# A change to a kernel

A Trainium2 kernel in raw Bass. Each change is traced through the code before it is run; then its result is given, and at the end why.

## The inputs

From the reference program:

~~~python
D_MODEL = 2048
BATCH = 1
SEQ = 256
DEPTH = 1
N_MIXERS = 2
N_META = 16
CONV_WIDTH = 31
HEAD_DIM = 64
N_HEADS = D_MODEL // HEAD_DIM
N_KV_HEADS = N_HEADS // 8
GROUP = N_HEADS // N_KV_HEADS
WINDOW = 128
BLOCK = 128
N_BUCKETS = 32
MAX_DISTANCE = 128
D_FF = ((8 * D_MODEL + 3 * 256 - 1) // (3 * 256)) * 256
QKV_WIDTH = (N_HEADS + 2 * N_KV_HEADS) * HEAD_DIM
RMS_EPS = 1e-6
LN_EPS = 1e-5
NEG_INF = -1e30
CHUNK = 64
CONV_WIDTH_2 = 1024
CONV_K = 3
SGU_WIDTH = 1024
SGU_HEADS = 8
SGU_HEAD_DIM = SGU_WIDTH // SGU_HEADS
SGU_BLOCK = 128
N_BRANCH = 2
IN_COLS = 3 * CONV_WIDTH_2 + 2 * SGU_WIDTH + N_BRANCH * D_MODEL
N_GROUPS = 4
EXPERTS_PER_GROUP = 4
N_EXPERTS = N_GROUPS * EXPERTS_PER_GROUP
TOP_K_INNER = 2
D_EXPERT = D_MODEL // 4
EPS = 1e-6
_drawn_inputs = setup_inputs
def setup_inputs(seed=0):
    out = dict(first_inputs(seed))
    for name, value in second_inputs(seed + 1).items():
        if name != "x":
            out[name + "_2"] = value
    return out
def setup_inputs(seed=0):
    import zlib
    import numpy as np
    out = dict(_drawn_inputs(seed))
    spreads = {}
    factors = {'norm_ffn_post': 3.191,
     'norm_mix_g_2': 3.529,
     'sgu_ln_g_2': 8.0,
     'sgu_ln_b_2': 29.941,
     'sgu_b_s_2': 6.987,
     'norm_ffn_g_2': 4.716,
     'b_router_group_2': 4.571,
     'b_router_expert_2': 64.0,
     'norm_final_g_2': 7.892}
    for name, (base, spread) in spreads.items():
        noise = np.random.default_rng([zlib.crc32(name.encode()), seed]).standard_normal(out[name].shape)
        drawn = base * np.exp(spread * noise) if base else spread * noise
        out[name] = jnp.asarray(drawn.astype(out[name].dtype))
    for name, factor in factors.items():
        out[name] = (out[name] * factor).astype(out[name].dtype)
    return out
~~~

## The kernel

This version passes the check below. Parts that the changes do not touch are left out, as marked.

~~~python
from contextlib import ExitStack, contextmanager
import concourse.bass as bass
from concourse import mybir
ALU = mybir.AluOpType
ACT = mybir.ActivationFunctionType
AX_X = mybir.AxisListType.X
F32 = mybir.dt.float32
F32R = mybir.dt.float32r
BF16 = mybir.dt.bfloat16
I32 = mybir.dt.int32
P = 128
PANEL = 2048
# ... lines 13 to 25 left out
    before = [t.k for t, _ in counted]
# ... lines 27 to 41 left out
):
# ... lines 43 to 48 left out
    NC = D // BANK
# ... lines 50 to 79 left out
    G = UP + 2 * CT
    MOE = G + KT
# ... lines 82 to 88 left out
    with ctx:
# ... lines 90 to 114 left out
        st = sb("st", [P, 96])
# ... lines 116 to 161 left out
        EPS_AT, LN_EPS_AT, WARM = 88, 89, 90
# ... lines 163 to 169 left out
        FIRST_ROWS, FIRST_TURN = (4, 5, 6, 7), (3, 1, 2, 4)
# ... lines 171 to 295 left out
        def _(sp):
# ... lines 297 to 312 left out
            def first_panel(s):
                m, g = divmod(s, 2)
                panel(0, s, columns(w_in, g * D + m * P), P, first=True)
            first_panel(0)
            first_panel(1)
# ... lines 318 to 323 left out
            first_panel(2)
            first_panel(3)
# ... lines 326 to 392 left out
            with sp.Fori(0, GROUPS) as g:
                job(g * JOB + MOE, g * PER)
# ... lines 395 to 397 left out
            with sp.If(extra > GROUPS):
                job(MOE + GROUPS * JOB, over * PER)
# ... lines 400 to 407 left out
        def _(pool):
# ... lines 409 to 413 left out
            pool.affine_select(out=ident[:, :], in_=ident[:, :], compare_op=ALU.not_equal, fill=1.0, base=0,
# ... lines 415 to 453 left out
            pool.affine_select(out=wsT[:, 0, :], in_=wsT[:, 0, :], compare_op=ALU.is_gt, fill=0.0, base=0,
# ... lines 455 to 472 left out
        def _(a):
            own = Tally(act_own)
            fn = nc.scalar.activation
            def hi(n, s):
                if not (isinstance(n, int) and n + s < 2):
                    a.wait_ge(mm_done, n + (s - 1))
                a.wait_ge(raw_in[s % RING], n * 4 + (16 * (s // RING) + 16))
                fn(whi[:, s % 2, :], raw[:, s % RING, :], ACT.Copy).then_inc(hi_ready, 1)
            def expert_hi(n, s):
                a.wait_ge(whi_used, n + (s - 1 - MOE))
                a.wait_ge(lo_ready, n + (s - 1 - B))
                a.wait_ge(raw_in[s % RING], n * 4 + (16 * (s // RING) + 16))
                fn(whi[:, s % 2, :], raw[:, s % RING, :], ACT.Copy).then_inc(hi_ready, 1)
            def root(src, dst, scale, eps):
                fn(dst, src, ACT.Sqrt, bias=eps, scale=scale).then_inc(root_ready, 1)
            def warm(q):
                fn(st[:, WARM + q:WARM + q + 1], st[:, EPS_AT:EPS_AT + 1], ACT.Sqrt)
# ... lines 490 to 504 left out
            root(st[:, SS:SS + 3], st[:, RT:RT + 3], 1.0 / D, st[:, EPS_AT:EPS_AT + 1])
            a.wait_ge(vec_ready, 1)
            for k in range(KT):
                if k == 2:
                    hi(0, 0)
                if k == 10:
                    hi(0, 1)
# ... lines 512 to 514 left out
            def a_group(g):
                for s in range(4):
# ... lines 517 to 519 left out
                    hi(g * 4, s + 2)
                    if s % 2:
                        fn(sgA[:, m, :], ps[:, 4 + s, 0:TM], ACT.Sigmoid,
# ... lines 523 to 545 left out
            def silu_tile(j, s):
                a.wait_ge(z_ready, j + (s + 1))
                a.wait_ge(u_ready, j + (s - 1 + 2))
                fn(sg[:, s % 2, :], xs[:, s % 2, :], ACT.Sigmoid).then_inc(zs_ready, 1)
# ... lines 550 to 565 left out
            def b_group(j, last=False):
                for s in range(4):
                    if not (last and s >= 2):
                        hi(j + B, s + 2)
# ... lines 570 to 577 left out
            def post(q, n):
                warm(q)
                for b in range(TOK * NC):
# ... lines 581 to 585 left out
                    if b in (NC, TOK * NC - 1):
                        u = b // NC - (b == NC)
                        a.wait_ge(var_ready, 3 + 2 * q + u + 1)
                        bias = st[:, BIAS2 + u:BIAS2 + u + 1] if q else st[:, EPS_AT:EPS_AT + 1]
                        root(st[:, SS + u:SS + u + 1], st[:, RT + u:RT + u + 1], 1.0 / D, bias)
                hi(n, 0)
# ... lines 592 to 594 left out
            def row_roots(q):
                a.wait_ge(ssq_ready, 2 + 10 * q + 10)
                for t in range(TOK):
                    root(st[:, SS + t:SS + t + 1], st[:, RT + t:RT + t + 1], 1.0 / D, st[:, EPS_AT:EPS_AT + 1])
            def pre(ssq_at, added):
                for t in range(TOK):
# ... lines 601 to 603 left out
                    root(st[:, SS + t:SS + t + 1], st[:, RT + t:RT + t + 1], 1.0 / D, st[:, EPS_AT:EPS_AT + 1])
            def turn(count, gain, bank, n, panels):
                for k in range(KT):
                    if k in panels:
                        hi(n, panels[k])
# ... lines 609 to 615 left out
            hi(C, 2)
# ... lines 617 to 621 left out
            def c_group(g, first=False):
                for s in range(4):
                    a.wait_ge(mm_done, g * 4 + (C + s + 1))
                    half(g * 4 + F_C, s, 4 + s)
                    if not (first and s == 0):
                        hi(g * 4 + C, s + 2)
                    if s % 2:
                        a.wait_ge(feat_free, g * 4 + (F_C + s + 4))
                        a.wait_ge(hid_ready, g * 2 + (s // 2 + 2 - 1))
                        fn(sg[:, s // 2, :], xs[:, s // 2, :], ACT.Sigmoid).then_inc(sig_c, 1)
# ... lines 632 to 634 left out
            def rows(n0, src, step, count, ready):
                def group(j, last=False):
                    for s in range(4):
                        if not (last and s >= 2):
                            hi(j + n0, s + 2)
# ... lines 640 to 652 left out
            for q in range(1, 8):
                hi(ZV, q + 2)
# ... lines 655 to 658 left out
            def v_sigmoids(bs):
                for b in bs:
                    a.wait_ge(varg, b + 1)
                    fn(vscr[:, b * BANK:(b + 1) * BANK], vscr[:, b * BANK:(b + 1) * BANK], ACT.Sigmoid).then_inc(vsig, 1)
            def halves(n0, f0, j, first=False):
                for s in range(4):
                    a.wait_ge(mm_done, j + (n0 + s + 1))
                    half(j + f0, s, 4 + s)
                    hi(j + n0, s + 2)
# ... lines 668 to 670 left out
            for t in range(TOK):
                a.wait_ge(var_ready, 7 + t + 1)
                fn(st[:, RT + t:RT + t + 1], st[:, MV + 2 * t + 1:MV + 2 * t + 2], ACT.Sqrt, bias=st[:, EPS_AT:EPS_AT + 1]).then_inc(root_ready, 1)
# ... lines 674 to 677 left out
            with a.Fori(0, (CT) // 4) as r:
                j = r * 4
                for s in range(4):
# ... lines 681 to 683 left out
                    hi(j + U, s + 2)
# ... lines 685 to 687 left out
                    fn(sg[:, s % 2, :], sg[:, s % 2, :], ACT.Sigmoid).then_inc(usig, 1)
            a.sem_inc(gate_ready, 2)
            def gt_group(j, last=False):
                for s in range(4):
# ... lines 692 to 695 left out
                    if not (last and s == 3):
                        hi(j + GT, s + 2)
                    fn(tile_of(tiles, j, s), xs[:, s % 2, :], ACT.Sigmoid).then_inc(gate_ready, 1)
# ... lines 699 to 702 left out
            for q in range(4):
# ... lines 704 to 708 left out
                if q == 1:
                    hi(UP, 1)
            with a.Fori(0, (2 * CT) // 4) as r:
                j = r * 4
                for s in range(4):
# ... lines 714 to 716 left out
                    hi(j + UP, s + 2)
# ... lines 718 to 720 left out
            def g_group(j, last=False):
                for s in range(4):
                    if not (last and s >= 2):
                        hi(j + G, s + 2)
# ... lines 725 to 734 left out
            def row_root(t):
                a.wait_ge(rsum_ready, t + 1)
                root(st[:, SS + t:SS + t + 1], st[:, RT + t:RT + t + 1], 1.0 / D, st[:, EPS_AT:EPS_AT + 1])
# ... lines 738 to 747 left out
            def token_hi(q):
                for t in range(TOK):
                    a.wait_ge(xn_ready, t * NC + q + 1)
                    a.wait_ge(rscale_ready, t + 1)
                    fn(tH[:, t, q * BANK:(q + 1) * BANK], tmp[:, t, q * BANK:(q + 1) * BANK], ACT.Copy,
                       scale=st[:, RS + t:RS + t + 1]).then_inc(thi_ready, 1)
# ... lines 754 to 757 left out
            def gathered_hi(count, q, bank=None):
                b = 3 - 2 * (q % 2) if bank is None else bank
                a.wait_ge(rows_turned, count + (q + 1))
                fn(xg[:, 0, 4 * q:4 * q + 4, :].rearrange("p k c -> p (k c)"), ps[:, b, :], ACT.Copy).then_inc(xg_hi, 1)
            def turned_hi(count, dst):
                a.wait_ge(hid_turned, count)
                fn(dst[:, 0, :, :].rearrange("p k c -> p (k c)"), ps[:, 2, :], ACT.Copy).then_inc(hT_hi, 1)
            def result_hi(count=None):
                for c in range(NC):
                    if count is not None and c < NC - 1:
                        a.wait_ge(y_full, count + c + 1)
                    elif count is not None:
                        a.wait_ge(mm_done, jobs * JOB + MOE)
                    fn(yh[:, 0, c * BANK:(c + 1) * BANK], ps[:, 4 + c, :], ACT.Copy).then_inc(y_hi, 1)
            def silu_gate(done):
                a.wait_ge(mm_done, done)
                fn(gsl, ps[:, 0, :], ACT.Sigmoid).then_inc(sig_g, 1)
            def job_rest(jb, n):
                a.wait_ge(slot_done, jb + 1)
                fn(SelT, ps[:, 3, 0:2 * P].rearrange("p (t c) -> p t c", t=TOK), ACT.Copy).then_inc(selT_ready, 1)
                fn(st[:, SLOTW:SLOTW + PER], ps[:, 3, 2 * P:2 * P + PER], ACT.Copy).then_inc(selT_ready, 1)
                def gate_up(n, s0, turn_at):
                    for q in range(6):
                        expert_hi(n, s0 + q)
                    turned_hi(turn_at, hT)
                    silu_gate(n + (s0 + 4))
                    expert_hi(n, s0 + 6)
                    expert_hi(n, s0 + 7)
                with a.Fori(0, PER - 2) as e:
                    gate_up(n + e * 12, 8, jb * PER + e + 1)
                    for r in range(4):
                        expert_hi(n + e * 12, 16 + r)
                gate_up(n, JOB - 16, jb * PER + PER - 1)
                expert_hi(n, JOB - 8)
                gathered(jb * 4 + 4, 0)
                expert_hi(n, JOB - 7)
                gathered(jb * 4 + 4, 1)
                expert_hi(n, JOB - 6)
                gathered_hi(jb * 4 + 4, 0)
                gathered(jb * 4 + 4, 2)
                expert_hi(n, JOB - 5)
                turned_hi(jb * PER + PER, hT_last)
                gathered_hi(jb * 4 + 4, 1)
                expert_hi(n, JOB - 4)
                gathered(jb * 4 + 4, 3)
                gathered_hi(jb * 4 + 4, 2)
                expert_hi(n, JOB - 3)
# ... lines 805 to 834 stand in the diff
            a.wait_ge(jobs_ready, 1)
            jobs = nc.scalar.value_load(sti[0:1, 0:1], min_val=GROUPS, max_val=GROUPS + 1)
            with a.Fori(1, jobs) as jb:
                n = jb * JOB + MOE
                hi(n, 0)
                hi(n, 1)
                result_hi()
                for q in range(2, 6):
                    expert_hi(n, q)
                silu_gate(n + 4)
                expert_hi(n, 6)
                expert_hi(n, 7)
                job_rest(jb, n)
            warm(5)
            result_hi(jobs * (NC - 1))
            for c in range(NC):
                for t in range(TOK):
                    a.wait_ge(fin_added, 2 * c + t + 1)
                    fn(raw[:, c, t * BANK:(t + 1) * BANK], h[:, t, c * BANK:(c + 1) * BANK], ACT.Square,
                       accum_out=st[:, SSQ + NC * t + c:SSQ + NC * t + c + 1]).then_inc(fin_sq, 1)
            a.wait_ge(fin_sum, 2)
            for t in range(TOK):
                root(st[:, SS + t:SS + t + 1], st[:, RT + t:RT + t + 1], 1.0 / D, st[:, EPS_AT:EPS_AT + 1])
            a.wait_ge(fin_scale, 2)
            for c in range(NC):
                a.wait_ge(fin_gained, c + 1)
                tc = tmp[:, 1, c * BANK:(c + 1) * BANK]
                fn(tc, tc, ACT.Copy, scale=st[:, RS + 1:RS + 2]).then_inc(fin_t1, 1)
        @block.vector
        def _(v):
            own = Tally(dve_own)
            V = nc.vector
            def lo(n, s):
                v.wait_ge(hi_ready, n + (s + 1))
                V.tensor_tensor(wlo[:, s % 2, :], raw[:, s % RING, :], whi[:, s % 2, :], ALU.subtract).then_inc(lo_ready, 1)
            def expert_lo(n, s):
                v.wait_ge(mm_done, n + (s - 1))
                lo(n, s)
            def flat(x3):
                return x3.rearrange("p k c -> p (k c)")
            def tile_of(t, j, s):
                if isinstance(j, int):
                    return t[:, j + s, :]
                return t[:, ds(j + s, 1), :].rearrange("p a c -> p (a c)")
            V.memset(st[:, 0:EPS_AT], 0.0).then_inc(var_ready, 1)
            V.memset(st[:, EPS_AT:EPS_AT + 1], RMS_EPS).then_inc(var_ready, 1)
# ... lines 881 to 1137 left out
            def ch_group(g, between=()):
                for s in range(4):
# ... lines 1140 to 1142 left out
                    if between:
                        between[s]()
# ... lines 1145 to 1246 left out
            def row_add(t, c):
                if t * NC + c < TOK * NC - 1:
                    v.wait_ge(tok_done, 14 + t * NC + c + 1)
                else:
                    v.wait_ge(mm_done, MOE)
# ... lines 1252 to 1271 left out
            def token_lo(q):
                for t in range(TOK):
                    v.wait_ge(thi_ready, q * TOK + t + 1)
                    V.scalar_tensor_tensor(out=tL[:, t, q * BANK:(q + 1) * BANK], in0=tmp[:, t, q * BANK:(q + 1) * BANK],
                                           scalar=st[:, RS + t:RS + t + 1], in1=tH[:, t, q * BANK:(q + 1) * BANK],
                                           op0=ALU.mult, op1=ALU.subtract).then_inc(tlo_ready, 1)
# ... lines 1278 to 1295 left out
            gate = cols(8).rearrange("p (t c) -> p t c", t=TOK)
            pg = cols(2)
            zz = cols(2)
            rank = cols(2)
            inlow = cols(2)
            slot = cols(TOK * (GROUPS + 2)).rearrange("p (t c) -> p t c", t=TOK)
            ovf = cols(4)
            num = cols(4)
            jf = cols(2)
            low = cols(2)
            pick = cols(TOK * EXPERTS).rearrange("p (t g e) -> p t g e", t=TOK, g=GROUPS)
            assert at[0] <= 512 and OHG == TOK * NL + 2 + 16 and GATE == OHG + 32
            dg = st[:, 56:64].rearrange("p (t c) -> p t c", t=TOK)
            eg = st[:, 64:72].rearrange("p (t c) -> p t c", t=TOK)
            d1 = st[:, 72:80].rearrange("p (t c) -> p t c", t=TOK)
            e1 = st[:, 80:88].rearrange("p (t c) -> p t c", t=TOK)
            def bc(x2, n):
                return x2.rearrange("p (t a) -> p t a", a=1).to_broadcast([P, TOK, n])
            for i in range(GROUPS):
                V.memset(pri[:, :, i], float(GROUPS - i))
                V.memset(num[:, i:i + 1], float(i))
            V.memset(slot[:, :, GROUPS + 1], 0.0)
            def first_max(oh, d):
                step(V.tensor_scalar(eq, d, 0.0, None, ALU.is_equal))
                step(V.tensor_tensor(eq, eq, pri, ALU.mult))
                step(V.reduce_max(mx, eq, AX_X))
                step(V.tensor_tensor(oh, eq, bc(mx, 4), ALU.is_equal))
            def select(jb):
                for t in range(TOK):
                    V.tensor_scalar(Sel[:, t, :], iota, slot[:, t, ds(jb, 1)], None, ALU.is_equal).then_inc(sel_ready, 1)
            v.wait_ge(tri_ready, 2)
            own.mark(V.tensor_copy(iota, iota.bitcast(I32)))
            v.wait_ge(bias_in, 32)
            v.wait_ge(rscale_ready, 2)
            v.wait_ge(logits_done, 1)
            for t in range(TOK):
                own.mark(V.scalar_tensor_tensor(out=lg[:, t, :], in0=ps[:, t, 0:NL], scalar=st[:, RS + t:RS + t + 1], in1=brow[:, :],
                                                op0=ALU.mult, op1=ALU.add))
            own.wait(v)
            step(V.reduce_max(mx, lg[:, :, 0:GROUPS], AX_X))
            V.tensor_tensor(dg, lg[:, :, 0:GROUPS], bc(mx, 4), ALU.subtract).then_inc(r_shift, 1)
            v.wait_ge(r_shift, 1)
# ... lines 1338 to 1343 stand in the diff
            step(V.tensor_tensor(eq, ohg, rk, ALU.mult))
            step(V.reduce_sum(rank, eq, AX_X))
            step(V.tensor_scalar(inlow, rank, float(P), None, ALU.is_lt))
            step(V.tensor_scalar(rank, rank, 1.0, None, ALU.add))
            step(V.tensor_tensor(low, inlow, rank, ALU.mult))
            step(V.tensor_tensor(slot[:, :, 0:GROUPS], ohg, bc(low, GROUPS), ALU.mult))
            select(0)
            def overflow():
                step(V.tensor_tensor(low, rank, low, ALU.subtract))
                step(V.tensor_scalar(zz, inlow, float(P), float(-P), ALU.mult, ALU.add))
                step(V.tensor_tensor(slot[:, :, GROUPS], low, zz, ALU.add))
                step(V.reduce_sum(jf[:, 0:1], ovf, AX_X))
                step(V.tensor_scalar(jf[:, 0:1], jf[:, 0:1], float(GROUPS), None, ALU.add))
                step(V.tensor_tensor(ovf, ovf, num, ALU.mult))
                step(V.reduce_sum(jf[:, 1:2], ovf, AX_X))
                V.tensor_copy(sti[:, :], jf).then_inc(jobs_ready, 1)
            def chosen_logits():
                le = lg[:, :, GROUPS:GROUPS + EXPERTS].rearrange("p t (g e) -> p t g e", e=PER)
                og = ohg.rearrange("p t (g a) -> p t g a", a=1).to_broadcast([P, TOK, GROUPS, PER])
                step(V.tensor_tensor(pick, le, og, ALU.mult))
                step(V.reduce_sum(sel, pick.rearrange("p t g e -> p t e g"), AX_X))
# ... lines 1365 to 1372 stand in the diff
                first_max(oh2, sel)
                step(V.tensor_tensor(oh1, oh1, oh2, ALU.add))
            def chosen_gates():
                v.wait_ge(r_exp, 2)
                step(V.tensor_tensor(gate, oh1, e1, ALU.mult))
                step(V.reduce_sum(zz, gate, AX_X))
                step(V.reduce_sum(pg, eg, AX_X))
                step(V.tensor_tensor(zz, zz, pg, ALU.mult))
                step(V.reciprocal(zz, zz))
                V.tensor_tensor(gate, gate, bc(zz, 4), ALU.mult).then_inc(gates_done, 1)
            def gathered_lo(count, q, bank=None):
                v.wait_ge(xg_hi, count + (q + 1))
                b = 3 - 2 * (q % 2) if bank is None else bank
                V.tensor_tensor(flat(xg[:, 1, 4 * q:4 * q + 4, :]), ps[:, b, :], flat(xg[:, 0, 4 * q:4 * q + 4, :]),
                                ALU.subtract).then_inc(xg_lo, 1)
            def turned_lo(count, dst):
                v.wait_ge(hT_hi, count)
                V.tensor_tensor(flat(dst[:, 1, :, :]), ps[:, 2, :], flat(dst[:, 0, :, :]), ALU.subtract).then_inc(hT_lo, 1)
            def result_lo(count, chunks=range(NC)):
                for c in chunks:
                    v.wait_ge(y_hi, count + (c + 1))
                    V.tensor_tensor(yh[:, 1, c * BANK:(c + 1) * BANK], ps[:, 4 + c, :], yh[:, 0, c * BANK:(c + 1) * BANK],
                                    ALU.subtract).then_inc(y_lo, 1)
            def take(t, count, chunks=range(NC), bank=4):
                for c in chunks:
                    v.wait_ge(scat_done, count + (NC * t + c + 1))
                    hc = h[:, t, c * BANK:(c + 1) * BANK]
                    V.tensor_tensor(hc, hc, ps[:, bank + c, :], ALU.add).then_inc(add_done, 1)
            def silu_gate(count):
                v.wait_ge(sig_g, count)
                V.tensor_tensor(gsl, gsl, ps[:, 0, :], ALU.mult).then_inc(gsl_ready, 1)
            def hidden(n, last, weight, count):
                v.wait_ge(mm_done, n + last)
# ... lines 1406 to 1412 stand in the diff
                def gate_up(n, s0, count, turn_at):
                    for q in range(1, 6):
                        expert_lo(n, s0 + q)
                    turned_lo(turn_at, hT)
                    silu_gate(count)
                    expert_lo(n, s0 + 6)
                    expert_lo(n, s0 + 7)
                with v.Fori(0, PER - 2) as e:
                    gate_up(n + e * 12, 8, jb * PER + e + 2, jb * PER + e + 1)
                    expert_lo(n + e * 12, 16)
                    expert_lo(n + e * 12, 17)
                    hidden(n + e * 12, 16, e + (SLOTW + 1), jb * PER + e + 2)
# ... lines 1425 to 1430 stand in the diff
                expert_lo(n, JOB - 7)
                expert_lo(n, JOB - 6)
                gathered_lo(jb * 4 + 4, 0)
                expert_lo(n, JOB - 5)
                turned_lo(jb * PER + PER, hT_last)
                gathered_lo(jb * 4 + 4, 1)
                expert_lo(n, JOB - 4)
                gathered_lo(jb * 4 + 4, 2)
                expert_lo(n, JOB - 3)
# ... lines 1440 to 1467 stand in the diff
            with v.Fori(1, jobs) as jb:
                n = jb * JOB + MOE
                lo(n, 0)
                result_lo(jb * 4, (0, 1))
                lo(n, 1)
                result_lo(jb * 4, (2, 3))
                expert_lo(n, 2)
                take(0, jb * 8, (0,))
                expert_lo(n, 3)
                take(0, jb * 8, (1, 2))
                expert_lo(n, 4)
                take(0, jb * 8, (3,))
                expert_lo(n, 5)
                silu_gate(jb * PER + 1)
                take(1, jb * 8, (0,))
                expert_lo(n, 6)
                take(1, jb * 8, (1, 2))
                expert_lo(n, 7)
                take(1, jb * 8, (3,))
                expert_lo(n, 8)
                job_rest(jb, n)
            result_lo(jobs * 4, (0, 1))
            for c in range(NC):
                for t in range(TOK):
                    v.wait_ge(fin_scat, 2 * c + t + 1)
                    hc = h[:, t, c * BANK:(c + 1) * BANK]
                    V.tensor_tensor(hc, hc, ps[:, 4 * (1 - t) + c, :], ALU.add).then_inc(fin_added, 1)
                if c + 2 < NC:
                    result_lo(jobs * 4, (c + 2,))
            v.wait_ge(fin_sq, TOK * NC)
            for t in range(TOK):
                V.reduce_sum(st[:, SS + t:SS + t + 1], st[:, SSQ + NC * t:SSQ + NC * (t + 1)], AX_X).then_inc(fin_sum, 1)
            for t in range(TOK):
                v.wait_ge(root_ready, 14 + t + 1)
                V.reciprocal(st[:, RS + t:RS + t + 1], st[:, RT + t:RT + t + 1]).then_inc(fin_scale, 1)
            v.wait_ge(fin_scale, 1)
            v.wait_ge(gain_in, 112)
            for c in range(NC):
                V.scalar_tensor_tensor(out=tmp[:, 0, c * BANK:(c + 1) * BANK], in0=h[:, 0, c * BANK:(c + 1) * BANK],
                                       scalar=st[:, RS:RS + 1], in1=gB[:, c * BANK:(c + 1) * BANK],
                                       op0=ALU.mult, op1=ALU.mult).then_inc(fin_t0, 1)
        @block.tensor
        def _(pe):
# ... lines 1511 to 1649 left out
            def last_row_pair(n, step, between=None):
# ... lines 1651 to 1666 left out
                for c in range(NC):
# ... lines 1668 to 1674 left out
                    if between:
                        between(c)
            def row_stage(n0, step, count, between=None):
# ... lines 1678 to 1683 left out
                last_row_pair(n0 + count - 4, step + count - 4, between)
# ... lines 1685 to 1809 left out
            feature_stage(GT, F_E + GT - CH, 2 * KT)
            def up_group(j, arrival=None):
                for s in range(4):
                    for b in range(2):
                        i = feature_panel(j + UP, s, j * 2 + (F_UP + 2 * s + b + 1), 4 + (2 * s + b) % 4,
                                          k0=(s % 2) * CT, count=CT, part=b, width=2 * P,
                                          arrival=arrival if s < 2 and b == 0 else None)
                    i.then_inc(mm_done, 1)
            up_group(0, arrival=lambda k: pe.wait_ge(pair_lo, k // 4 + 1))
            with pe.Fori(1, (2 * CT) // 4) as r:
                up_group(r * 4)
            pe.wait_ge(feat_free, F_END + 4)
            pe.wait_ge(vm_ready, 4)
            for b in range(8):
                open_bank(b)
            NL = GROUPS + EXPERTS
            def turn_tokens(t, c):
                pe.wait_ge(add_done, 16 + t * NC + c + 1)
                for k in range(4):
                    i = tr(ps[:, t * NC + c, k * P:(k + 1) * P], h[:, t, (4 * c + k) * P:(4 * c + k + 1) * P], ident[:, :])
                i.then_inc(tt_turned, 1)
            def logits(t, c):
                pe.wait_ge(tt_ready if t else tt_first, c + 1)
                if t == 0 and c == 0:
                    pe.wait_ge(wr_scaled, 1)
                for k in range(4 * c, 4 * c + 4):
                    i = mm(ps[:, t, 0:NL], tiles[:, k, t * P:(t + 1) * P], wr[:, k, :], start=(k == 0), stop=(k == KT - 1))
                return i
            def first_rows(c):
                turn_tokens(0, c)
                if c >= 2:
                    logits(0, c - 2)
            def fill(count):
                for _ in range(count):
                    mm(ps[:, 3, 0:P], ones[:, :], ones[:, :], start=True, stop=True)
            row_stage(G, S_G, KT, first_rows)
            turn_tokens(1, 0)
            turn_tokens(1, 1)
            turn_tokens(1, 2)
            logits(0, 2)
            turn_tokens(1, 3)
            logits(0, 3)
# ... lines 1852 to 1858 stand in the diff
            tri = wsT[:, 0, :]
            mm(ps[:, 2, 0:4], tri, ohg[:, 0:4], start=True, stop=True)
            mm(ps[:, 2, 4:8], ones[:, :], ohg[:, 0:4], start=True, stop=False)
# ... lines 1862 to 1868 stand in the diff
                    pe.wait_ge(tlo_ready, TOK * (q + 1))
                else:
                    pe.wait_ge(rows_ready, count + q)
                for t in range(TOK):
                    for src in (tH, tL):
                        i = mm(ps[:, bank, :], Sel[:, t, :], src[:, t, q * BANK:(q + 1) * BANK],
                               start=(t == 0 and src is tH), stop=(t == TOK - 1 and src is tL))
                i.then_inc(gath_done, 1)
            def turn_rows(count, q, bank=None):
                pe.wait_ge(rows_ready, count + (q + 1))
                if q >= 2 and bank is None:
                    pe.wait_ge(xg_lo, count + q - 1)
                b = 3 - 2 * (q % 2) if bank is None else bank
                for k in range(4):
                    i = tr(ps[:, b, k * P:(k + 1) * P], tok_rows[:, (4 * q + k) * P:(4 * q + k + 1) * P], ident[:, :])
                i.then_inc(rows_turned, 1)
            def in_panel(n, s, q, bank):
                pe.wait_ge(hi_ready, n + (s + 1))
                for o in range(2):
                    for k in range(4):
                        i = mm(ps[:, bank, :], xg[:, o, 4 * q + k, :], whi[:, s % 2, k * DE:(k + 1) * DE],
                               start=(q == 0 and o == 0 and k == 0), stop=False)
                i.then_inc(whi_used, 1)
                pe.wait_ge(lo_ready, n + (s + 1 - B))
                for k in range(4):
                    i = mm(ps[:, bank, :], xg[:, 0, 4 * q + k, :], wlo[:, s % 2, k * DE:(k + 1) * DE],
                           start=False, stop=(q == 3 and k == 3))
                i.then_inc(mm_done, 1)
            def expert_in(n, s0, bank):
                for q in range(4):
                    in_panel(n, s0 + q, q, bank)
            def down_panel(n, s, r, src):
                def banks(o, w):
                    for c in range(NC):
                        i = mm(ps[:, 4 + c, :], src[:, o, r, :], w[:, s % 2, c * BANK:(c + 1) * BANK],
                               start=False, stop=True, skip_group_check=True)
                    return i
                pe.wait_ge(hi_ready, n + (s + 1))
                banks(0, whi)
                banks(1, whi).then_inc(whi_used, 1)
                pe.wait_ge(lo_ready, n + (s + 1 - B))
                banks(0, wlo).then_inc(mm_done, 1)
# ... lines 1911 to 1938 left out
            def slots():
                pe.wait_ge(gates_done, 1)
                for t in range(TOK):
                    tr(ps[:, 3, t * P:(t + 1) * P], Sel[:, t, :].bitcast(F32), ident[:, :])
                for t in range(TOK):
                    i = mm(ps[:, 3, 2 * P:2 * P + PER], Sel[:, t, :].bitcast(F32), gates[:, 4 * t:4 * t + 4],
                           start=(t == 0), stop=(t == TOK - 1))
                i.then_inc(slot_done, 1)
            def job_rest(jb, n):
                def gate_up(n, s0, count):
                    pe.wait_ge(gsl_ready, count)
                    expert_in(n, s0, 0)
                    turn_hidden(count)
                    expert_in(n, s0 + 4, 1)
                for b in range(4, 8):
                    open_bank(b)
                with pe.Fori(0, PER - 2) as e:
                    gate_up(n + e * 12, 8, jb * PER + e + 1)
                    pe.wait_ge(hT_lo, jb * PER + e + 1)
                    for r in range(ET):
                        down_panel(n + e * 12, 16 + r, r, hT)
                pe.wait_ge(gsl_ready, jb * PER + PER - 1)
                expert_in(n, JOB - 16, 0)
                turn_hidden(jb * PER + PER - 1)
                in_panel(n, JOB - 12, 0, 1)
                in_panel(n, JOB - 11, 1, 1)
                in_panel(n, JOB - 10, 2, 1)
                pe.wait_ge(gsl_ready, jb * PER + PER)
                pe.wait_ge(selT_ready, jb * 2 + 2)
                pe.wait_ge(sel_ready, jb * 2 + 4)
                gather(jb * 4 + 4, 0)
                in_panel(n, JOB - 9, 3, 1)
                gather(jb * 4 + 4, 1)
                pe.wait_ge(hT_lo, jb * PER + PER - 1)
                down_panel(n, JOB - 8, 0, hT)
                turn_rows(jb * 4 + 4, 0)
                gather(jb * 4 + 4, 2)
                down_panel(n, JOB - 7, 1, hT)
                turn_hidden(jb * PER + PER)
                turn_rows(jb * 4 + 4, 1)
                down_panel(n, JOB - 6, 2, hT)
                gather(jb * 4 + 4, 3)
                turn_rows(jb * 4 + 4, 2)
                down_panel(n, JOB - 5, 3, hT)
                pe.wait_ge(hT_lo, jb * PER + PER)
                down_panel(n, JOB - 4, 0, hT_last)
                turn_rows(jb * 4 + 4, 3)
                for r in range(1, ET - 1):
                    down_panel(n, JOB - 4 + r, r, hT_last)
                last_down_panel(n, JOB - 1, ET - 1, hT_last)
            pe.wait_ge(tri_ready, 3)
            pe.wait_ge(sel_ready, 2)
            gather(0, 0, FIRST_ROWS[0])
            gather(0, 1, FIRST_ROWS[1])
            turn_rows(0, 0, FIRST_TURN[0])
            gather(0, 2, FIRST_ROWS[2])
            turn_rows(0, 1, FIRST_TURN[1])
            def first_panel(q):
# ... lines 1997 to 2016 stand in the diff
            with pe.Fori(1, jobs) as jb:
                n = jb * JOB + MOE
                pe.wait_ge(xg_hi, jb * 4 + 4)
                pe.wait_ge(xg_lo, jb * 4 + 4)
                in_panel(n, 0, 0, 0)
                in_panel(n, 1, 1, 0)
                scatter_first(jb, 0)
                in_panel(n, 2, 2, 0)
                scatter_first(jb, 1)
                scatter_first(jb, 2)
                in_panel(n, 3, 3, 0)
                scatter_first(jb, 3)
                in_panel(n, 4, 0, 1)
                scatter_second(jb, 0)
                in_panel(n, 5, 1, 1)
                scatter_second(jb, 1)
                scatter_second(jb, 2)
                scatter_second(jb, 3)
                slots()
                in_panel(n, 6, 2, 1)
                in_panel(n, 7, 3, 1)
                pe.wait_ge(add_done, jb * 8 + 24)
                job_rest(jb, n)
            pe.wait_ge(xg_lo, jobs * 4 + 4)
            for c in range(NC):
                pe.wait_ge(y_lo, jobs * 4 + c + 1)
                scatter(0, 4, (c,), fin_scat)
                scatter(1, 0, (c,), fin_scat)
_INS = ['x', 'meta_tokens', 'conv_w_in', 'conv_b_in', 'conv_w_dw', 'conv_b_dw', 'conv_ln_g', 'conv_ln_b',
        'conv_w_out', 'conv_b_out', 'norm_mix_pre', 'norm_mix_post', 'norm_ffn_pre', 'norm_ffn_post',
        'ffn_w_gate', 'ffn_w_up', 'ffn_w_down', 'norm_mix_g_2', 'w_in_2', 'conv_w_2', 'sgu_ln_g_2', 'sgu_ln_b_2',
        'sgu_w_s_2', 'sgu_b_s_2', 'w_up_conv_2', 'w_up_sgu_2', 'w_out_2', 'norm_ffn_g_2', 'w_router_group_2',
        'b_router_group_2', 'w_router_expert_2', 'b_router_expert_2', 'w_exp_gate_2', 'w_exp_up_2',
        'w_exp_down_2', 'norm_final_g_2']
def kernel(**inputs):
    import numpy as np
    import concourse.bacc as bacc
    from concourse.bass_utils import run_bass_kernel_spmd
    nc = bacc.Bacc("TRN2", target_bir_lowering=False, num_devices=1)
    arrays, args = {}, []
    for name in _INS:
# ... lines 2058 to 2064 left out
~~~

## The check

Each version is built for the chip and then run in the instruction-level simulator with its race detector on. The run must end, and the outputs must be finite and agree with the reference within bounds. A version can fail by a data race, a semaphore race, a deadlock, NaN or inf, wrong values, a read of memory that it has not written, or a refusal by the build. The simulator fills memory that was never written with NaN and refuses most reads of bytes that still belong to an earlier tile.

## Change 1, to the kernel above

~~~diff
--- before.py
+++ after.py
@@ -805,30 +805,30 @@
                 expert_hi(n, JOB - 2)
                 gathered_hi(jb * 4 + 4, 3)
                 expert_hi(n, JOB - 1)
-            token_hi(0)
-            token_hi(1)
-            hi(MOE, 0)
-            token_hi(2)
+            for q in range(NC):
+                token_hi(q)
+                if q == 1:
+                    hi(MOE, 0)
             gathered(0, 0, FIRST_ROWS[0])
-            token_hi(3)
             gathered(0, 1, FIRST_ROWS[1])
             gathered_hi(0, 0, FIRST_TURN[0])
-            hi(MOE, 1)
             gathered(0, 2, FIRST_ROWS[2])
             gathered_hi(0, 1, FIRST_TURN[1])
             gathered(0, 3, FIRST_ROWS[3])
+            hi(MOE, 1)
             gathered_hi(0, 2, FIRST_TURN[2])
+            gathered_hi(0, 3, FIRST_TURN[3])
             expert_hi(MOE, 2)
-            gathered_hi(0, 3, FIRST_TURN[3])
             expert_hi(MOE, 3)
             expert_hi(MOE, 4)
+            expert_hi(MOE, 5)
+            silu_gate(MOE + 4)
+            expert_hi(MOE, 6)
             a.wait_ge(r_shift, 1)
             fn(st[:, 64:72], st[:, 56:64], ACT.Exp).then_inc(r_exp, 1)
             a.wait_ge(r_shift, 2)
             fn(st[:, 80:88], st[:, 72:80], ACT.Exp).then_inc(r_exp, 1)
-            expert_hi(MOE, 5)
-            silu_gate(MOE + 4)
-            expert_hi(MOE, 6)
+            fn(st[:, WARM + 5:WARM + 6], st[:, EPS_AT:EPS_AT + 1], ACT.Sigmoid)
             expert_hi(MOE, 7)
             job_rest(0, MOE)
             a.sem_inc(y_hi, NC)
@@ -1338,6 +1338,7 @@
             first_max(ohg, dg)
             v.sem_inc(r_mask, 1)
             token_lo(0)
+            token_lo(1)
             v.wait_ge(rank_done, 1)
             rk = ps[:, 2, 0:8].rearrange("p (t c) -> p t c", t=TOK)
             V.tensor_scalar(ovf, ps[:, 2, 8:12], float(P), None, ALU.is_gt)
@@ -1365,8 +1366,9 @@
                 step(V.reduce_max(mx, sel, AX_X))
                 V.tensor_tensor(d1, sel, bc(mx, 4), ALU.subtract).then_inc(r_shift, 1)
                 v.wait_ge(r_shift, 2)
-            def chosen_experts():
+            def first_expert():
                 first_max(oh1, d1)
+            def second_expert():
                 step(V.scalar_tensor_tensor(out=sel, in0=oh1, scalar=-1e30, in1=d1, op0=ALU.mult, op1=ALU.add))
                 step(V.reduce_max(mx, sel, AX_X))
                 step(V.tensor_tensor(sel, sel, bc(mx, 4), ALU.subtract))
@@ -1406,7 +1408,7 @@
                 v.wait_ge(gsl_ready, count)
                 V.scalar_tensor_tensor(out=hid, in0=ps[:, 1, :], scalar=st[:, ds(weight, 1)],
                                        in1=gsl, op0=ALU.mult, op1=ALU.mult).then_inc(hid_e, 1)
-            def job_rest(jb, n):
+            def job_rest(jb, n, between=None):
                 v.wait_ge(selT_ready, jb * 2 + 2)
                 hidden(n, 8, SLOTW, jb * PER + 1)
                 select(jb + 1)
@@ -1425,6 +1427,8 @@
                     expert_lo(n + e * 12, 18)
                     expert_lo(n + e * 12, 19)
                     expert_lo(n + e * 12, 20)
+                if between:
+                    between()
                 gate_up(n, JOB - 16, jb * PER + PER, jb * PER + PER - 1)
                 expert_lo(n, JOB - 8)
                 hidden(n, JOB - 8, SLOTW + PER - 1, jb * PER + PER)
@@ -1440,28 +1444,27 @@
                 expert_lo(n, JOB - 2)
                 gathered_lo(jb * 4 + 4, 3)
                 expert_lo(n, JOB - 1)
-            token_lo(1)
             token_lo(2)
+            token_lo(3)
             gathered_lo(0, 0, FIRST_TURN[0])
             lo(MOE, 0)
-            token_lo(3)
             gathered_lo(0, 1, FIRST_TURN[1])
             lo(MOE, 1)
             gathered_lo(0, 2, FIRST_TURN[2])
             gathered_lo(0, 3, FIRST_TURN[3])
             expert_lo(MOE, 2)
+            expert_lo(MOE, 3)
             chosen_logits()
-            expert_lo(MOE, 3)
-            chosen_experts()
             expert_lo(MOE, 4)
+            first_expert()
             expert_lo(MOE, 5)
             silu_gate(1)
+            expert_lo(MOE, 6)
+            second_expert()
+            expert_lo(MOE, 7)
             chosen_gates()
-            expert_lo(MOE, 6)
-            expert_lo(MOE, 7)
             expert_lo(MOE, 8)
-            overflow()
-            job_rest(0, MOE)
+            job_rest(0, MOE, overflow)
             v.sem_inc(y_lo, NC)
             v.wait_ge(jobs_ready, 1)
             jobs = nc.vector.value_load(sti[0:1, 0:1], min_val=GROUPS, max_val=GROUPS + 1)
@@ -1852,7 +1855,7 @@
             for c in range(NC):
                 i = logits(1, c)
             i.then_inc(logits_done, 1)
-            fill(6)
+            fill(4)
             pe.wait_ge(tri_ready, 1)
             pe.wait_ge(r_mask, 1)
             ohg = wk[:, OHG:OHG + 8]
@@ -1862,7 +1865,7 @@
             mm(ps[:, 2, 4:8], tri, ohg[:, 4:8], start=False, stop=True)
             mm(ps[:, 2, 8:12], ones[:, :], ohg[:, 0:4], start=True, stop=False)
             mm(ps[:, 2, 8:12], ones[:, :], ohg[:, 4:8], start=False, stop=True).then_inc(rank_done, 1)
-            fill(6)
+            fill(4)
             gates = wk[:, GATE:GATE + 8]
             def gather(count, q, bank=0):
                 if isinstance(count, int) and count == 0:
@@ -1997,20 +2000,20 @@
                 pe.wait_ge(xg_hi, q + 1)
                 pe.wait_ge(xg_lo, q + 1)
                 in_panel(MOE, q, q, 0)
-            first_panel(0)
             gather(0, 3, FIRST_ROWS[3])
             turn_rows(0, 2, FIRST_TURN[2])
+            first_panel(0)
+            turn_rows(0, 3, FIRST_TURN[3])
             first_panel(1)
-            turn_rows(0, 3, FIRST_TURN[3])
             first_panel(2)
             first_panel(3)
             pe.sem_inc(y_full, NC - 1)
             pe.sem_inc(scat_done, TOK * NC)
             in_panel(MOE, 4, 0, 1)
             in_panel(MOE, 5, 1, 1)
-            slots()
             in_panel(MOE, 6, 2, 1)
             in_panel(MOE, 7, 3, 1)
+            slots()
             job_rest(0, MOE)
             pe.wait_ge(jobs_ready, 1)
             jobs = nc.tensor.value_load(sti[0:1, 0:1], min_val=GROUPS, max_val=GROUPS + 1)
~~~

### Trace

1. Hunks in order.
 - ACT startup of job 0: `token_hi(0..3)` in a loop with `hi(MOE, 0)` after q=1. `hi(MOE, 1)` moves after `gathered(0, 3)`, and `gathered_hi(0, 3)` moves before `expert_hi(MOE, 2)`. Both Exps move after `expert_hi(MOE, 6)`. A Sigmoid into `st` column WARM+5 is added. Touches tH, tok_rows, xg, whi, gsl, st; thi_ready, xg_hi, hi_ready, r_shift, r_exp.
 - DVE: `token_lo(1)` moves before the rank_done wait (tL, tlo_ready).
 - DVE: `chosen_experts` is split into `first_expert` and `second_expert` (oh1, oh2, sel, eq, mx).
 - DVE: `job_rest` gains `between`, called after the expert loop.
 - DVE startup order: `token_lo(3)` earlier, chosen_* interleaved later, `overflow` passed as `between` (zz, low, slot, jf, ovf, sti; jobs_ready).
 - PE: `fill(6)` becomes `fill(4)` twice (bank 3).
 - PE: `gather(0, 3)` and `turn_rows(0, 2)` precede `first_panel(0)`; `turn_rows(0, 3)` follows it; `slots()` moves after panel 7 (banks 7, 2, 4, 0, 3).

2. ACT tokens. The loop gives token_hi(0), token_hi(1), hi(MOE,0), token_hi(2), token_hi(3). Only token_hi(3) moves, ahead of `gathered(0, 0, FIRST_ROWS[0])`. It waits `xn_ready` for t*4+4, at most 8, and `rscale_ready` 2. Does xn_ready depend on a gather? Its producer is in left-out lines; the printed DVE sequence after the logits holds no producer of it. token_hi(0) with t=1 already needs 5 of the 8. No printed dependence leads back. Destination columns 1536:2048 of tH differ from the other three; any aliasing of tH is in left-out lines.

3. DVE `token_lo(1)` before `v.wait_ge(rank_done, 1)`. It waits thi_ready 3 and 4, from ACT token_hi(1), which needs nothing later on DVE. Could PE be starved of rank? `v.sem_inc(r_mask, 1)` stands before token_lo(0), so PE can run the rank matmuls meanwhile. tlo_ready still counts q-major: 2, 4, 6, 8. `gather(0, 3)` waits `TOK * (q + 1)` = 8, met by token_lo(3), which now precedes gathered_lo(0, 0). No cycle.

4. Three-engine run of the first panels.
 - PE: gather 0 (bank 4), gather 1 (bank 5), turn 0 (bank 3, rows_ready 1), gather 2 (bank 6), turn 1 (bank 1, rows_ready 2), gather 3 (bank 7), turn 2 (bank 2, rows_ready 3), panel 0, turn 3 (bank 4, rows_ready 4), panels 1 to 3.
 - ACT: gathered 0, 1, gathered_hi 0, gathered 2, gathered_hi 1, gathered 3, hi(MOE,1), gathered_hi 2, gathered_hi 3, expert_hi 2.
 - Turn 2 needs gathered 2, which precedes gathered_hi 1 on ACT, whose turn 1 is already issued. Panel 0 needs xg_lo 1 and lo(MOE,0); DVE has gathered_lo 0 then lo 0, needing xg_hi 1 and hi_ready MOE+1, both earlier on ACT.
 - ACT gathered_hi 3 waits rows_turned 4, from turn 3 after panel 0; panel 0 does not need hi(MOE,1). Panel 1 needs lo 1 (hi_ready MOE+2), and hi(MOE,1) stands before gathered_hi 2. Panels 2 and 3 need xg_lo 3 and 4, before expert_lo 2. Every wait is met.

5. Banks in that stretch. Could turn 3 write bank 4 while ACT still copies gather 0 out? `pe.wait_ge(rows_ready, count + (q + 1))` is 4, met only after all four ACT copies. Turn 2 writes bank 2, which held the rank counts DVE reads: PE waited `sel_ready` 2, incremented by select(0) after those reads. Bank 0 held logits t=0; r_mask came after DVE read them, and PE waited it. Bank 1 is rewritten by in_panel(MOE, 4), after first_panel(3) waited xg_lo 4. Bank 4 is reopened in job_rest, later still. The Trainium skill's PSUM page says two engines on one bank and quadrant at once raise an error rather than stall; each pair here has a semaphore between.

6. whi and wlo slots. expert_hi(MOE, 2) waits whi_used 1 and lo_ready MOE+1-B, so panel 0's readers of slot 0 are done. hi(MOE, 1) waits mm_done MOE, unchanged by its later place. expert_lo(MOE, 3), now before chosen_logits, waits mm_done MOE+2 and hi_ready MOE+4; both come without r_shift. Panel order is unchanged on every queue, so the counts hold.

7. Exps after expert_hi 6. Is there a loop through r_exp?
 - ACT expert_hi 6 needs whi_used 5 and lo 4; silu_gate needs mm_done MOE+4. DVE does lo 4, first_expert, lo 5, silu_gate(1), lo 6, second_expert, none waiting on r_exp.
 - `r_shift` 2 is raised by chosen_logits, before lo 4. The Exps then run, the Sigmoid runs, and expert_hi 7 needs whi_used 6 and lo 5, done.
 - DVE lo 7 waits hi_ready MOE+8 from expert_hi 7; chosen_gates then waits r_exp 2, raised before it. Closed.

8. `slots()` after panel 7. PE waits gates_done 1, set by chosen_gates, which follows expert_lo 7 and precedes expert_lo 8. expert_lo 8 needs expert_hi 8, inside ACT job_rest after `a.wait_ge(slot_done, jb + 1)`. The chain runs chosen_gates, slots, selT copies, expert_hi 8, expert_lo 8, in one direction. Sel still holds job 0: DVE `select(jb + 1)` comes after selT_ready 2. Bank 3 was last read by gathered_lo 0, covered by xg_lo.

9. Split chooser. first_expert writes oh1 from d1; second_expert reads oh1 and d1, overwrites sel and mx. d1 is complete at `v.wait_ge(r_shift, 2)`. chosen_gates still reads oh1 after the sum with oh2. eq and mx are not used by the expert_lo calls between. ACT writes only e1 and eg. Values are the same.

10. overflow inside job_rest. It overwrites zz, which the last multiply of chosen_gates reads without a step after it; expert_lo 8 and hidden stand between, with waits that depend on gates_done through slots and hi_ready 8. It reads rank, low and inlow, untouched by chosen_*. Does a select read slot column 4 too early? job_rest(0) selects column 1; column 4 is first selected at jb=3. jobs_ready is waited by ACT, PE and DVE only after their job_rest(0), so none blocks DVE before the increment. The SP's wait is in left-out lines, near `sp.If(extra > GROUPS)` after all four normal jobs. `step` is defined in left-out lines; the call is outside `v.Fori`, so no loop repeats its marks. The `jb` loop passes no between.

11. New Sigmoid. Column 90+5=95 is inside `st` of 96, on ACT, SBUF to SBUF fp32. Its input EPS_AT was used by earlier roots. `warm(5)` writes the same column later on the same engine; nobody reads it. ACT is strict FIFO by the Trainium skill's TensorE page, and expert_hi 7's increment with the PE-dependent waits afterwards lies between the two writes. No hazard.

12. `fill(4)`. It only writes bank 3 before turn 0 on the same engine; no reader and no count depends on it.

13. Weighing. No fault is met on the printed lines. The riskiest new access is turn 3 into bank 4 after panel 0 and its readers, closed by `pe.wait_ge(rows_ready, count + (q + 1))` and first_panel(3)'s `pe.wait_ge(xg_lo, q + 1)`. Left-out aliasing of tH/tL remains the residual risk. The forecast is a pass.

Verdict before the run: it passes the check (chance of passing: 88 in 100).

### Result

The version passed the check. It also gave the right result on a Trainium2 chip.

## Why change 1 passed

A near version deadlocked:

~~~text
DeadlockException: Deadlock detected!
simulate(): machine quiescent with 38 timeline(s) still parked — deadlock:
  core 0 I-10256: parked on SemWait { wait: SyncWait { sync_type: semaphore, id: 183, ant_name: Some("gates_done"), wait_mode: sem_ge_imm, wait_value: Some(1), wait_reg: None }, receive_overhead_ns: 29 }
  core 0 I-1154: parked on SemWait { wait: SyncWait { sync_type: semaphore, id: 212, ant_name: Some("fin_added"), wait_mode: sem_ge_imm, wait_value: Some(2), wait_reg: None }, receive_overhead_ns: 35 }
[cut]
~~~

From that version to this one:

~~~diff
--- before.py
+++ after.py
@@ -1463,6 +1463,6 @@
             second_expert()
             expert_lo(MOE, 7)
+            chosen_gates()
             expert_lo(MOE, 8)
-            chosen_gates()
             job_rest(0, MOE, overflow)
             v.sem_inc(y_lo, NC)
~~~

The riskiest move is `chosen_gates()`: it now follows `expert_lo(MOE, 7)` and must still precede `expert_lo(MOE, 8)`.

The code fixes that order. `slots()` on PE opens with `pe.wait_ge(gates_done, 1)`, and its last matmul raises `slot_done`. In job 0, ACT reaches panel 8 only inside `job_rest`, after `a.wait_ge(slot_done, jb + 1)`. `expert_lo(MOE, 8)` calls `lo`, which waits `hi_ready` for MOE+9, the increment of that `expert_hi`. So `gates_done` must be raised before DVE waits for panel 8.

The near version puts `expert_lo(MOE, 8)` first. DVE then waits for ACT, ACT for `slot_done`, PE for `gates_done`, and DVE raises `gates_done` only later. The message prints a wait for `gates_done` at 1, parked as I-10256; it is likely the one in `slots()`, since no engine is named. The `fin_added` wait is likely downstream.

In the passing order `chosen_gates()` needs only `r_exp` 2. ACT raises that after `expert_hi(MOE, 6)` and before `expert_hi(MOE, 7)`; the first Exp needs `r_shift` 1, and the second `r_shift` 2, which `chosen_logits()` raises before `expert_lo(MOE, 4)`. Panel 7 does not depend on `slots()`, which PE issues after it.

The trace in hindsight. The forecast was right. Step 8 decided it, with step 7 supplying `r_exp`: "The chain runs chosen_gates, slots, selT copies, expert_hi 8, expert_lo 8, in one direction." The near version reverses one link and deadlocks.

Step 13 ranked turn 3 into bank 4 as riskiest; the near run shows a narrower margin at `chosen_gates()`, which step 8 had already closed.

Steps 2 and 10 left the producer of `xn_ready`, any aliasing of tH, `step` and the SP wait to left-out lines. The simulator run met no failure there, and the chip run gave the right result; neither proves every schedule.

To carry over. When work is interleaved between numbered panels on several in-order queues, find the first panel whose producer stands behind a wait on that work, here panel 8 behind `slot_done`, and check that the work is issued before its own queue waits for that panel.
